# A change to a kernel

A Trainium2 kernel in Tile. Each change is traced through the code before it is run; then its result is given, and at the end why.

## The inputs

From the reference program:

~~~python
D_MODEL = 1024
BATCH = 1
SEQ = 512
DEPTH = 1
SSM_GROUP = 16
SSM_WIDTH = D_MODEL // 2
SSM_GROUPS = SSM_WIDTH // SSM_GROUP
SSM_STATE = 64
CONV_WIDTH = D_MODEL
CONV_K = 3
D_FF = 4 * D_MODEL
NORM_EPS = 1e-6
DT_MIN = 1e-3
DT_MAX = 1e-1
SPLIT_SIZES = (SSM_WIDTH, CONV_WIDTH, CONV_WIDTH, CONV_WIDTH, D_MODEL, D_MODEL)
IN_COLS = sum(SPLIT_SIZES)
SPLIT_POINTS = tuple(int(v) for v in np.cumsum(SPLIT_SIZES)[:-1])
CTX_LEN = 256
GRID_W = 64
MIX_W = D_MODEL
F_W = MIX_W // 2
F_GROUPS = 4
F_GROUP_W = F_W // F_GROUPS
DN_W = MIX_W - F_W
DN_HEADS = 4
DK = DN_W // DN_HEADS
DV = DN_W // DN_HEADS
QK_W = DN_HEADS * DK
V_W = DN_HEADS * DV
CONV_CH = 2 * QK_W + V_W
W_IN = F_W + CONV_CH + V_W + 4 * DN_HEADS
CHUNK = 64
N_GROUPS = 4
EXPERTS_PER_GROUP = 8
N_EXPERTS = N_GROUPS * EXPERTS_PER_GROUP
TOP_K = 2
D_EXPERT = D_MODEL // 2
MOE_BLOCK = 128
EPS = 1e-6
_drawn_inputs = setup_inputs
def setup_inputs(seed=0):
    out = dict(first_inputs(seed))
    for name, value in second_inputs(seed + 1).items():
        if name != "x":
            out[name + "_2"] = value
    return out
def setup_inputs(seed=0):
    import zlib
    import numpy as np
    out = dict(_drawn_inputs(seed))
    spreads = {}
    factors = {'lam_re': 64.0,
     'lam_im': 30.208,
     'log_dt': 28.752,
     'ssm_b_re': 39.779,
     'ssm_b_im': 31.544,
     'ssm_c_re': 38.712,
     'ssm_c_im': 40.552,
     'conv_b': 4.546,
     'norm_mlp_g': 2.725,
     'ctx_2': 5.347,
     'c_ctx_2': 8.0,
     'b_mod_2': 4.131,
     'norm1_g_2': 7.313,
     'onorm_g_2': 8.0,
     'norm2_g_2': 4.418,
     'b_group_2': 8.0,
     'b_router_2': 25.938,
     'final_g_2': 8.456}
    for name, (base, spread) in spreads.items():
        noise = np.random.default_rng([zlib.crc32(name.encode()), seed]).standard_normal(out[name].shape)
        drawn = base * np.exp(spread * noise) if base else spread * noise
        out[name] = __import__('jax').numpy.asarray(drawn.astype(out[name].dtype))
    for name, factor in factors.items():
        out[name] = (out[name] * factor).astype(out[name].dtype)
    return out
~~~

## The kernel

This version passes the check below. Parts that the changes do not touch are left out, as marked.

~~~python
import math
import numpy as np
from contextlib import ExitStack
import concourse.bass as bass
from concourse import mybir
F32 = mybir.dt.float32
F32R = mybir.dt.float32r
BF16 = mybir.dt.bfloat16
I32 = mybir.dt.int32
AF = mybir.ActivationFunctionType
ALU = mybir.AluOpType
PSUM = bass.MemoryType.PSUM
P = 128
D = 1024
T = 512
KD = D // P
MAGIC = 1.5 * 2.0 ** 23
FILL = 1
NW = 12
INLINE = 3
def f(t):
    return t.bitcast(F32)
def consts_np():
# ... lines 24 to 30 left out
    same = (p[:, None] // 64) == (p[None, :] // 64)
# ... lines 32 to 42 left out
    parts["ab"] = np.tile(np.concatenate([np.arange(32) * 16, np.arange(16)]), (P, 1))
    parts["iota"] = np.tile(np.arange(T), (P, 1))
# ... lines 45 to 50 left out
    def cs(num, den):
        a = 2 * np.pi * ((num % den).astype(np.float64)) / den
        return np.cos(a).astype(f32), np.sin(a).astype(f32)
# ... lines 54 to 64 left out
CONSTS, COFF = consts_np()
class Kern:
    def __init__(self, tc, es, ins):
        self.tc, self.nc, self.es, self.ins = tc, tc.nc, es, ins
        self.n = 0
        self.fillers = []
    def nm(self, s):
        self.n += 1
        return f"{s}_{self.n}"
    def pool(self, name, bufs=1, space=None, es=None, **kw):
        es = es or self.es
        if space is None:
            return es.enter_context(self.tc.tile_pool(name=name, bufs=bufs, **kw))
        return es.enter_context(self.tc.tile_pool(name=name, bufs=bufs, space=space, **kw))
    def fill(self, n=1):
        for _ in range(n):
            while self.fillers:
                try:
                    next(self.fillers[0])
                    break
                except StopIteration:
                    self.fillers.pop(0)
    def drain_fillers(self):
        while self.fillers:
            self.fill()
    def weights(self, w, r0, kt, c0, cols):
        nc = self.nc
        W = self.wp.tile([P, 8, 256], F32, tag="w", bufs=2, name=self.nm("w"))
        nc.sync.dma_start(
            W[:, :kt, :cols], w[r0:r0 + kt * P, c0:c0 + cols].rearrange("(k p) c -> p k c", p=P))
        for c in range(0, cols, P):
            H = self.wp.tile([P, 8, P], F32R, tag="wh", bufs=2, name=self.nm("wh"))
            L = self.wp.tile([P, 8, P], F32R, tag="wl", bufs=2, name=self.nm("wl"))
            nc.scalar.copy(H[:, :kt], W[:, :kt, c:c + P])
            self.lsub.tensor_sub(L[:, :kt], W[:, :kt, c:c + P], f(H[:, :kt]))
            yield H, L
    def acc3(self, ps, H, L, aH, aL, kt, sl=slice(None)):
        nc = self.nc
        for k in range(kt):
            nc.tensor.matmul(ps, H[:, k], aH[:, k, sl], start=(k == 0), stop=False)
            nc.tensor.matmul(ps, H[:, k], aL[:, k, sl], start=False, stop=False)
        for k in range(kt):
            nc.tensor.matmul(ps, L[:, k], aH[:, k, sl], start=False, stop=(k == kt - 1))
    def dense(self, w, aH, aL, consume, c0, ncols, r0=0, kt=8, fill=0):
        m = 0
        for c in range(c0, c0 + ncols, 256):
            for H, L in self.weights(w, r0, kt, c, 256):
                ps = self.pp.tile([P, T], F32, tag="acc", bufs=3, name=self.nm("acc"))
                self.acc3(ps, H, L, aH, aL, kt)
                consume(m, ps)
                m += 1
                self.fill(fill)
    def split(self, src, H, L):
        self.nc.scalar.copy(H, src)
        self.nc.vector.tensor_sub(L, src, f(H))
    def rsqrt(self, out, v, w, q, scale, eps):
        V = self.nc.vector
        V.tensor_scalar(w, v, scale, eps, op0=ALU.mult, op1=ALU.add)
        V.tensor_scalar(out.bitcast(I32), w.bitcast(I32), -0.5, 1597463007.0, op0=ALU.mult, op1=ALU.add)
        for _ in range(3):
            V.tensor_mul(q, out, out)
            V.scalar_tensor_tensor(q, q, -0.5, w, op0=ALU.mult, op1=ALU.mult)
            V.scalar_tensor_tensor(out, q, 1.5, out, op0=ALU.add, op1=ALU.mult)
    def sums(self, out, sq, nt):
        for t in range(nt):
            self.nc.tensor.matmul(out[:, t:t + 1], sq[:, t * P:(t + 1) * P], self.ones[:, 0:1], start=True, stop=True,
                                  skip_group_check=True)
    def spread(self, ps, r, nt):
        nc = self.nc
        pt = self.pp.tile([P, T], F32, tag="tp", bufs=1, name=self.nm("tp"))
        nc.tensor.transpose(pt[:nt, :P], r, self.ident)
        rt = self.cp.tile([4, P], F32, tag="rt", bufs=2, name=self.nm("rt"))
        nc.vector.tensor_copy(rt[:nt], pt[:nt, :P])
        for t in range(nt):
            nc.tensor.matmul(ps[:, t * P:(t + 1) * P], self.ident[:nt, t:t + 1].broadcast_to([nt, P]), rt[:nt],
                             start=True, stop=True, skip_group_check=True)
    def small4(self, n=4):
        return [self.cp.tile([P, n], F32, tag=f"sm{n}{i}", bufs=2, name=self.nm("sm")) for i in range(3)]
    def exp_small(self, pool, out, x, shape, tag):
        nc = self.nc
        k = pool.tile(shape, F32, tag=tag + "k", name=self.nm("ek"))
        r = pool.tile(shape, F32, tag=tag + "r", name=self.nm("er"))
        x0 = pool.tile(shape, F32, tag=tag + "x", name=self.nm("ex"))
        ki = pool.tile(shape, I32, tag=tag + "i", name=self.nm("ei"))
# ... lines 149 to 166 left out
    def setup(self):
# ... lines 168 to 175 left out
        pk = self.cp.tile([P, ins["c_pack"].shape[1]], F32, name="pk")
        nc.scalar.dma_start(pk, ins["c_pack"])
        self.c = {k: pk[:, o:o + n] for k, (o, n) in COFF.items()}
        self.ident = self.c["ident"]
        self.ones = self.cp.tile([P, P], F32, name="ones")
# ... lines 181 to 183 left out
        rows = [("b_in", 44), ("norm_mix_g", 8), ("conv_b", 8), ("conv_w", 24), ("norm_mlp_g", 8),
                ("norm_final_g", 8), ("ssm_d", 4)]
        vr = tp.tile([P, P], F32, name="vr")
        nc.vector.memset(vr, 0.0)
        self.v = {}
        vt = self.cp.tile([P, P], F32, name="vt")
# ... lines 190 to 200 left out
        lr = tp.tile([32, P], F32, name="lr")
# ... lines 202 to 205 left out
        self.lam = self.cp.tile([P, 32], F32, name="lam")
        pt = self.pp.tile([P, T], F32, tag="tp", bufs=1, name=self.nm("tp"))
# ... lines 208 to 211 left out
        self.wr = self.cp.tile([P, 8, 36], F32, name="wr")
        self.br = self.cp.tile([P, 36], F32, name="br")
# ... lines 214 to 216 left out
    def transpose(self, out, in_, eng=None):
        nc = self.nc
        pt = self.pp.tile([P, T], F32, tag="tp", bufs=1, name=self.nm("tp"))
        nc.tensor.transpose(pt[:, :P], in_, self.ident)
        (eng or nc.vector).tensor_copy(out, pt[:, :P])
    def load_rows(self, ap, tag, pool=None):
        xt = (pool or self.ap_).tile([P, 4, D], F32, tag=tag, name=self.nm("xt"))
        for t in range(4):
            (self.nc.sync, self.nc.scalar)[t % 2].dma_start(xt[:, t], ap[t * P:(t + 1) * P, :])
        return xt
    def to_cols(self, xt, take):
        for k in range(KD):
            pt = self.pp.tile([P, T], F32, tag="acc", bufs=3, name=self.nm("acc"))
            for t in range(4):
                self.nc.tensor.transpose(pt[:, t * P:(t + 1) * P], xt[:, t, k * P:(k + 1) * P], self.ident)
            take(k, pt)
    def load_x(self, ap):
        nc = self.nc
        ss, rr, rw, rq = (self.cp.tile([P, 4], F32, name="x" + n) for n in ("ss", "rr", "rw", "rq"))
        xt = self.load_rows(ap, "D")
        for t in range(4):
            sq = self.a2.tile([P, D], F32, tag="F", name=f"sq{t}")
            nc.scalar.activation(sq, xt[:, t], AF.Square, accum_out=ss[:, t:t + 1])
        self.rsqrt(rr, ss, rw, rq, 1.0 / D, 1e-6)
        xn = self.ap_.tile([P, 4, D], F32, tag="E", name="xn")
# ... lines 242 to 244 left out
        def take(k, pt):
            nc.scalar.activation(self.aH[:, k], pt, AF.Copy, scale=g[:, k:k + 1])
            nc.vector.scalar_tensor_tensor(
                self.aL[:, k], pt, g[:, k:k + 1], f(self.aH[:, k]), op0=ALU.mult, op1=ALU.subtract)
        self.to_cols(xn, take)
    def s5_prep(self, kp, sp):
        nc, ins = self.nc, self.ins
        S = [P, 16]
        def t(tag):
            return sp.tile(S, F32, tag=tag, name=self.nm(tag))
# ... lines 255 to 260 left out
        V = nc.vector
# ... lines 262 to 308 left out
        ph = sp.tile(S, F32R, name="phh")
# ... lines 310 to 313 left out
        FS = [P, 16, 48]
        fa = kp.tile(FS, F32, name="fa")
        fb = sp.tile(FS, F32, name="fb")
# ... lines 317 to 322 left out
        self.fa, self.mag = fa, kp.tile(S, F32, name="magk")
        V.tensor_copy(self.mag, mag)
        bw = sp.tile([P, 2, 16, 16], F32, name="bw")
# ... lines 326 to 328 left out
        bd = sp.tile([P, 2, 16, 32], F32, name="bd")
        nc.gpsimd.memset(bd, 0.0)
        BS = [P, 16, 16]
        m1 = sp.tile(BS, F32, name="m1")
        m2 = sp.tile(BS, F32, name="m2")
# ... lines 334 to 341 left out
        self.bbT = kp.tile([P, 2, 4, P], F32, name="bbT")
        self.ccT = kp.tile([P, 2, 4, P], F32, name="ccT")
# ... lines 344 to 347 left out
        cw = sp.tile([P, 2, 4, 64], F32, name="cw")
# ... lines 349 to 351 left out
        for i in range(2):
            for j4 in range(4):
                cd = sp.tile([P, P], F32, tag="cd", bufs=2, name=self.nm("cd"))
# ... lines 355 to 358 left out
    def s5(self, sp, u, zH, zL):
        nc = self.nc
        V, G = nc.vector, nc.gpsimd
        S = [P, T]
        def t(tag, bufs=1):
            return sp.tile(S, F32, tag=tag, bufs=bufs, name=self.nm(tag))
        st = {}
        for j in range(16):
# ... lines 367 to 379 left out
            for i in range(2):
                b = self.pp.tile(S, F32, tag="q", bufs=4, name=self.nm("bu"))
# ... lines 382 to 406 left out
            if j % 4 == 3:
                i4 = j // 4
                y = self.pp.tile(S, F32, tag="q", bufs=4, name=self.nm("y"))
# ... lines 410 to 420 left out
    def block1(self):
        nc, ins = self.nc, self.ins
        V, A = nc.vector, nc.scalar
        B = [P, KD, T]
# ... lines 425 to 428 left out
        self.aH = ap_.tile(B, F32R, tag="B", name="xH")
        self.aL = ap_.tile(B, F32R, tag="C", name="xL")
        self.halfpi = self.cp.tile([P, 1], F32, name="halfpi")
# ... lines 432 to 441 left out
        u = a2.tile([P, 4, T], F32, tag="U", name="u")
        def take_u(m, ps):
            A.activation(u[:, m], ps, AF.Identity, bias=b_in[:, m:m + 1])
        self.dense(w_in, xH, xL, take_u, 0, 512)
        zz = a2.tile([P, 2, 4, T], F32R, tag="Z", name="zz")
# ... lines 447 to 449 left out
        cH = ap_.tile(B, F32R, tag="D", name="cH")
        cL = ap_.tile(B, F32R, tag="E", name="cL")
        cw, cb = self.v["conv_w"], self.v["conv_b"]
        cv = self.pool("cv", es=es)
        vps = [cv.tile([P, T + 2], F32, name=f"vp{i}") for i in range(2)]
        for vp in vps:
            V.memset(vp[:, :2], 0.0)
        for i in range(0, 8, 2):
            st = {}
            def take_cg(m, ps):
                g = cv.tile([P, T], F32, tag="cg", bufs=3, name=self.nm("cg"))
                A.activation(g, ps, AF.Identity, bias=b_in[:, 12 + i + m:13 + i + m])
                st[m] = g
            def take_val(m, ps):
                ch = i + m
                vp = vps[m]
                V.scalar_tensor_tensor(vp[:, 2:], ps, b_in[:, 20 + ch:21 + ch], st[m], op0=ALU.add, op1=ALU.mult)
                c = cv.tile([P, T], F32, tag="cg", bufs=3, name=self.nm("cc"))
                V.tensor_scalar(c, vp[:, 2:], cw[:, 16 + ch:17 + ch], cb[:, ch:ch + 1], op0=ALU.mult, op1=ALU.add)
                V.scalar_tensor_tensor(c, vp[:, 1:T + 1], cw[:, 8 + ch:9 + ch], c, op0=ALU.mult, op1=ALU.add)
                V.scalar_tensor_tensor(c, vp[:, 0:T], cw[:, ch:ch + 1], c, op0=ALU.mult, op1=ALU.add)
                st[m] = c
            def take_bg(m, ps):
                ch = i + m
                c = st[m]
                V.scalar_tensor_tensor(c, ps, b_in[:, 4 + ch:5 + ch], c, op0=ALU.add, op1=ALU.mult)
                self.split(c, cH[:, ch], cL[:, ch])
# ... lines 477 to 479 left out
        yb = a2.tile(B, F32, tag="F", name="yb")
        def take_yb(m, ps):
            A.copy(yb[:, m], ps)
        self.dense(ins["w_conv_out"][0], cH, cL, take_yb, 0, D, fill=1)
        self.drain_fillers()
        def take_gc(m, ps):
            s = cv.tile([P, T], F32, tag="cg", bufs=3, name=self.nm("sg"))
            A.activation(s, ps, AF.Sigmoid, bias=b_in[:, 36 + m:37 + m])
            V.tensor_mul(yb[:, m], yb[:, m], s)
# ... lines 489 to 491 left out
        lp = tp = self.pool("late", es=aes)
        ya = lp.tile(B, F32, tag="G", name="ya")
        st = {}
        def take_gb(m, ps):
            s = tp.tile([P, T], F32, tag="sg", bufs=2, name=self.nm("sg"))
            A.activation(s, ps, AF.Sigmoid)
            st[m] = s
        for i in range(0, 8, 2):
            def take_ga(m, ps):
                V.tensor_mul(ya[:, i + m], ps, st[m])
            self.dense(ins["w_glu_b"][0], zH, zL, take_gb, i * P, 256, kt=4)
            self.dense(ins["w_glu_a"][0], zH, zL, take_ga, i * P, 256, kt=4)
        mH = ap_.tile(B, F32R, tag="D", name="mH")
        mL = ap_.tile(B, F32R, tag="E", name="mL")
        def take_gs(m, ps):
            s = tp.tile([P, T], F32, tag="sg", bufs=2, name=self.nm("sg"))
            A.activation(s, ps, AF.Sigmoid, bias=b_in[:, 28 + m:29 + m])
            V.tensor_mul(s, s, ya[:, m])
            V.tensor_add(s, s, yb[:, m])
            self.split(s, mH[:, m], mL[:, m])
        self.dense(w_in, xH, xL, take_gs, 3584, D)
        self.s0p = self.pool("s0p", es=self.wes, side="right")
        self.S0 = self.s0p.tile([P, 8, P], F32, name="S0")
        self.hp = hp = self.pool("hp", es=self.wes, side="right")
        self.hT = hT = hp.tile(B, F32, tag="hT", name="hT")
        self.sqa = hp.tile([P, T], F32, tag="sq", bufs=3, name="sqa")
        self.sqb = hp.tile([P, T], F32, tag="sq", bufs=3, name="sqb")
        self.to_cols(self.load_rows(ins["x"][0], "Z", a2), lambda k, pt: A.copy(hT[:, k], pt))
        gH = ap_.tile(B, F32R, tag="B", name="gH")
        gL = ap_.tile(B, F32R, tag="C", name="gL")
        sq = self.sqa
        g = self.v["norm_mlp_g"]
        def take_h(m, ps):
            V.tensor_add(hT[:, m], ps, hT[:, m])
            A.activation(gH[:, m], hT[:, m], AF.Copy, scale=g[:, m:m + 1])
            V.scalar_tensor_tensor(gL[:, m], hT[:, m], g[:, m:m + 1], f(gH[:, m]), op0=ALU.mult, op1=ALU.subtract)
            if m == 0:
                A.activation(sq, hT[:, m], AF.Square)
            else:
                s = tp.tile([P, T], F32, tag="sg", bufs=2, name=self.nm("sg"))
                A.activation(s, hT[:, m], AF.Square)
                V.tensor_add(sq, sq, s)
# ... lines 534 to 537 left out
        v2 = tp.tile([P, T], F32, name="v2")
        xp = self.pool("ctxk", es=fes)
        self.fillers.append(self.ctx_path(xp))
        gF = self.v["norm_final_g"]
        for gi in range(4):
            fH = ap_.tile(B, F32R, tag="D", name=self.nm("fH"))
            fL = ap_.tile(B, F32R, tag="E", name=self.nm("fL"))
            def take_f(m, ps):
                r = tp.tile([P, T], F32, tag="sg", bufs=2, name=self.nm("sg"))
                A.activation(r, ps, AF.Relu)
                V.tensor_mul(r, r, r)
                self.split(r, fH[:, m], fL[:, m])
            self.dense(ins["w_ff1"][0], gH, gL, take_f, gi * D, D, fill=FILL)
            if gi == 0:
                ps = self.pp.tile([P, T], F32, tag="acc", bufs=3, name=self.nm("acc"))
                nc.tensor.matmul(ps, self.ones, sq, start=True, stop=True)
                w = tp.tile([P, T], F32, tag="sg", bufs=2, name=self.nm("sg"))
                V.tensor_scalar(w, ps, 1.0 / D, 1e-6, op0=ALU.mult, op1=ALU.add)
                V.reciprocal(v2, w)
            def take_o(m, ps):
                s = tp.tile([P, T], F32, tag="sg", bufs=2, name=self.nm("sg"))
                V.tensor_mul(s, ps, v2)
                V.tensor_add(hT[:, m], hT[:, m], s)
                if gi == 3:
                    for dst, sc in ((self.sqa, 1.0), (self.sqb, gF[:, m:m + 1])):
                        if m == 0:
                            A.activation(dst, hT[:, m], AF.Square, scale=sc)
                        else:
                            s = tp.tile([P, T], F32, tag="sg", bufs=2, name=self.nm("sg"))
                            A.activation(s, hT[:, m], AF.Square, scale=sc)
                            V.tensor_add(dst, dst, s)
# ... lines 569 to 571 left out
        bes.close()
    def bview(self, a, shape):
        return a.broadcast_to(shape)
    def setup2(self, tp):
        nc, ins = self.nc, self.ins
        cp = self.cp
        vr = tp.tile([P, P], F32, name="vr2")
        vt = cp.tile([P, P], F32, name="vt2")
# ... lines 580 to 589 left out
        gw = tp.tile([P, 8, 16], F32, name="gw")
        nc.scalar.dma_start(gw, ins["w_in_2"][0][:, 2560:2576].rearrange("(k p) c -> p k c", p=P))
        self.gwH = cp.tile([P, 8, 16], F32R, name="gwH")
        self.gwL = cp.tile([P, 8, 16], F32R, name="gwL")
        self.split(gw, self.gwH, self.gwL)
        self.dtb = cp.tile([P, 8], F32, name="dtb")
        self.ea = cp.tile([P, 8], F32, name="ea")
        al = tp.tile([P, 8], F32, name="al")
# ... lines 598 to 600 left out
        self.eps = cp.tile([P, 1], F32, name="eps")
        nc.vector.memset(self.eps, 1e-6)
        self.id8 = cp.tile([8, 8], F32R, name="id8")
        nc.scalar.copy(self.id8, self.ident[:8, :8])
        self.modT = cp.tile([P, 2, 48], F32, name="modT")
    def mod(self):
        nc, ins = self.nc, self.ins
        with ExitStack() as es:
            mp = self.pool("mod", es=es)
            cv = mp.tile([16, P], F32, name="cv")
# ... lines 611 to 613 left out
            pt = self.pp.tile([P, T], F32, tag="tp", bufs=1, name=self.nm("tp"))
            nc.tensor.transpose(pt[:, :16], cv, self.ident[:16, :16])
            cT = mp.tile([P, 8, 32], F32, name="cT")
            nc.vector.memset(cT, 0.0)
            nc.vector.tensor_copy(cT[:, :, 0:2], pt[:, :16].rearrange("p (v k) -> p k v", v=2))
            bm = mp.tile([P, 3, 512], F32, name="bm")
# ... lines 620 to 625 left out
            for n in range(3):
                ps = self.pp.tile([P, T], F32, tag="q", bufs=4, name=self.nm("mod"))
                for k in range(8):
                    W = self.wp.tile([P, 8, 256], F32, tag="w", bufs=2, name=self.nm("w"))
# ... lines 630 to 637 left out
                rows = mp.tile([P, 512], F32, tag="rows", bufs=1, name=self.nm("rows"))
# ... lines 639 to 642 left out
                pt = self.pp.tile([P, T], F32, tag="tp", bufs=1, name=self.nm("tp"))
# ... lines 644 to 650 left out
    def gates(self, dp, aH, aL, nt):
        nc = self.nc
        V, A = nc.vector, nc.scalar
        S = [P, nt, 8]
        n = nt * P
        ps = self.pp.tile([P, T], F32, tag="acc", bufs=3, name=self.nm("acc"))
        self.acc3(ps[:16, :n], self.gwH, self.gwL, aH, aL, KD)
        gt = dp.tile([16, n], F32, tag="m", name=self.nm("gt"))
        A.copy(gt, ps[:16, :n])
        pt = self.pp.tile([P, T], F32, tag="tp", bufs=1, name=self.nm("tp"))
# ... lines 661 to 663 left out
        def t_(n):
            return dp.tile(S, F32, tag=n, name=self.nm(n))
# ... lines 666 to 671 left out
        A.activation(e, e, AF.Ln, bias=1.0)
        V.scalar_tensor_tensor(g, gx, 0.0, e, op0=ALU.max, op1=ALU.add)
        V.tensor_tensor(g, g, self.ea.unsqueeze(1).broadcast_to(S), op=ALU.mult)
        V.tensor_scalar(g, g, -1.0, None, op0=ALU.mult)
        return beta, g
    def delta(self, dp, nt, kT, k_tok, v_tok, beta, g, qT, Sb, fresh, E, oT):
        nc = self.nc
        V, A, M = nc.vector, nc.scalar, nc.tensor
        n = nt * P
        HT = 4 * nt
        W = HT * 64
        banks = W // 512
        hpb = 4 // banks
        def t_(tag, shape, dt=F32, bufs=1):
            return dp.tile(shape, dt, tag=tag, bufs=bufs, name=self.nm(tag))
        def q_(name):
            return self.pp.tile([P, T], F32, tag="q", bufs=4, name=self.nm(name))
# ... lines 689 to 705 left out
        pt = self.pp.tile([P, T], F32, tag="tp", bufs=1, name=self.nm("tp"))
# ... lines 707 to 713 left out
        Z = t_("Z", [P, 8, nt, 64])
# ... lines 715 to 732 left out
        A.activation(Zf, Zf, AF.Exp, scale=-1.0)
# ... lines 734 to 758 left out
        NI = 2 * HT
# ... lines 760 to 786 left out
        D = {0: x1[:, :HT], 1: x2[:, HT:NI]}
        Dt = {0: x2[:, :HT], 1: x1[:, HT:NI]}
        Pq = {0: Pq[:, :HT], 1: Pq[:, HT:NI]}
        U = t_("U", [P, 2, HT, 64])
# ... lines 791 to 823 left out
        UW = t_("m", [P, 2, HT, 64])
        for d in range(2):
            u4 = U[:, d].rearrange("p (h t) j -> p h t j", t=nt)
            def sc(a):
                return a[:, :, 4 * d:4 * d + 4].rearrange("p t h -> p h t").unsqueeze(3).broadcast_to([P, 4, nt, 64])
# ... lines 829 to 854 left out
        S = None if fresh else Sb[0]
# ... lines 856 to 863 left out
        for r in range(nch):
            fc = {0: r, 1: nch - 1 - r}
            es = esr[:, r]
            vn = self.pp.tile([P, T], F32, tag="tp", bufs=1, name=self.nm("vn"))
# ... lines 868 to 925 left out
            S = Sn
            yield
    def l2(self, sq, a, n, scale):
        nc = self.nc
        nt = n // P
        nc.scalar.activation(sq, a, AF.Square)
        ps = self.pp.tile([P, T], F32, tag="tp", bufs=1, name=self.nm("tp"))
        self.sums(ps, sq, nt)
        r, w, q = (x[:, :nt] for x in self.small4())
        self.rsqrt(r, ps[:, :nt], w, q, 1.0, 1e-6)
        pb = self.pp.tile([P, T], F32, tag="q", bufs=4, name=self.nm("bc"))
        self.spread(pb, r, nt)
        nc.vector.scalar_tensor_tensor(a, a, scale, pb[:, :n], op0=ALU.mult, op1=ALU.mult)
    def tok(self, src, dst, nt, h):
        nc = self.nc
        pt = self.pp.tile([P, T], F32, tag="tp", bufs=1, name=self.nm("tp"))
        for t in range(nt):
            nc.tensor.transpose(pt[:, t * P:(t + 1) * P], src[:, t * P:(t + 1) * P], self.ident)
        nc.scalar.copy(dst[:, :, h], pt[:, :nt * P].rearrange("p (t e) -> p t e", e=P))
    def ctx_path(self, xp):
        nc, ins = self.nc, self.ins
        V, A = nc.vector, nc.scalar
        n, nt = 256, 2
        yield from self.mod()
        kT = xp.tile([P, 4, n], F32, tag="kT", name="ckT")
        k_tok = xp.tile([P, nt, 4, P], F32, tag="kt", name="ckt")
        v_tok = xp.tile([P, nt, 4, P], F32, tag="vt", name="cvt")
        gp = xp
        ces = ExitStack()
        xp = self.pool("ctx", es=ces)
        cx = xp.tile([P, 2, D], F32, tag="cx", name="cx")
        nc.sync.dma_start(cx, ins["ctx_2"][0].rearrange("(t p) d -> p t d", p=P))
        ss, rr, rw, rq = (gp.tile([P, 2], F32, name="c" + n) for n in ("ss", "rr", "rw", "rq"))
        for t in range(2):
            sq = xp.tile([P, D], F32, tag="csq", name=self.nm("csq"))
# ... lines 961 to 964 left out
        G = gp.tile([P, 8], F32, name="gctx")
        V.tensor_scalar(G, self.modT[:, 1, 8:16], 1.0, None, op0=ALU.add)
        V.tensor_mul(G, G, self.v["norm1_g_2"])
        hH = xp.tile([P, KD, n], F32R, tag="hH", name="chH")
        hL = xp.tile([P, KD, n], F32R, tag="hL", name="chL")
        yield
        for k in range(KD):
            pt = self.pp.tile([P, T], F32, tag="tp", bufs=1, name=self.nm("tp"))
            for t in range(nt):
                nc.tensor.transpose(pt[:, t * P:(t + 1) * P], cx[:, t, k * P:(k + 1) * P], self.ident)
            y = xp.tile([P, n], F32, tag="cy", bufs=2, name=self.nm("cy"))
# ... lines 976 to 980 left out
        pads = [xp.tile([P, n + 2], F32, name=f"cpad{i}") for i in range(2)]
# ... lines 982 to 984 left out
        for h in range(8):
            if h % 2 == 0:
                wg = self.weights(ins["w_in_2"][0], 0, 8, 1024 + h * P, 256)
            H, L = next(wg)
            ps = self.pp.tile([P, T], F32, tag="acc", bufs=3, name=self.nm("acc"))
# ... lines 990 to 992 left out
            o = xp.tile([P, n], F32, tag="cy", bufs=2, name=self.nm("cy"))
            def tap(i):
                j = (3 + i) * 12 + 4 + h
                return cw[:, j:j + 1]
# ... lines 997 to 999 left out
            if h < 4:
                A.activation(kT[:, h], o, AF.Silu)
                sq = xp.tile([P, n], F32, tag="cy", bufs=2, name=self.nm("csq"))
# ... lines 1003 to 1011 left out
        with ExitStack() as des:
            dp = self.pool("cdl", es=des)
            E = dp.tile([P, 8, n], F32, name="cE")
            S1 = dp.tile([P, 8, P], F32, name="cS1")
            yield from self.delta(dp, nt, kT, k_tok, v_tok, beta, g, None, (self.S0, S1), True, E, None)
    def x_path(self):
        nc, ins = self.nc, self.ins
        V, A, M, Q = nc.vector, nc.scalar, nc.tensor, nc.gpsimd
        B = [P, KD, T]
        nt = 4
        hT, hp = self.hT, self.hp
        xp = self.pool("xp", es=self.wes, side="right")
# ... lines 1024 to 1027 left out
        x2d = self.dr.tile([P, KD, T], F32, name="x2d")
        self.lsub = Q
        def y_():
            return hp.tile([P, T], F32, tag="sq", bufs=3, name=self.nm("y"))
        def acc_():
            return self.pp.tile([P, T], F32, tag="acc", bufs=3, name=self.nm("acc"))
        G = self.cp.tile([P, 8], F32, name="gx")
# ... lines 1035 to 1041 left out
        e_ = self.cp.tile([P, 4], F32, name="e12")
# ... lines 1043 to 1049 left out
        xH = xp.tile(B, F32R, tag="B", name="hxH")
        xL = xp.tile(B, F32R, tag="C", name="hxL")
# ... lines 1052 to 1066 left out
        kT = dp.tile([P, 4, T], F32, tag="kT", name="kT")
        qT = dp.tile([P, 4, T], F32, tag="qT", name="qT")
        k_tok = dp.tile([P, nt, 4, P], F32, name="ktok")
        v_tok = dp.tile([P, nt, 4, P], F32, name="vtok")
        pad = dp.tile([P, 10, 66], F32, tag="pad", name="pad")
        Q.memset(pad, 0.0)
        def conv(tile_i, ps, out):
            pv = ps.rearrange("p (a b) -> p a b", b=64)
            o = out.rearrange("p (a b) -> p a b", b=64)
            A.copy(pad[:, 1:9, 1:65], pv)
            c = 4 * 12 + tile_i
            A.activation(o, pv, AF.Copy, scale=cw[:, c:c + 1])
            for i in range(3):
                for j in range(3):
                    if i == j == 1:
                        continue
                    c = (3 * i + j) * 12 + tile_i
                    V.scalar_tensor_tensor(o, pad[:, i:i + 8, j:j + 64], cw[:, c:c + 1], o, op0=ALU.mult, op1=ALU.add)
        def take_k(m, ps):
            y = y_()
            conv(4 + m, ps, y)
            A.activation(kT[:, m], y, AF.Silu)
            self.l2(y, kT[:, m], T, 1.0)
            self.tok(kT[:, m], k_tok, nt, m)
        def take_q(m, ps):
            y = y_()
            conv(m, ps, y)
            A.activation(qT[:, m], y, AF.Silu)
            self.l2(y, qT[:, m], T, P ** -0.5)
        def take_v(m, ps):
            y = y_()
            conv(8 + m, ps, y)
            A.activation(y, y, AF.Silu)
            self.tok(y, v_tok, nt, m)
        self.dense(w, xH, xL, take_k, 1024, 512)
        beta, g = self.gates(dp, xH, xL, nt)
        E = hp.tile([P, 8, T], F32, tag="hT", name="E")
        S1 = dp.tile([P, 8, P], F32, tag="pad", name="S1")
        late = {}
        def oT_():
            late["o"] = dp.tile([P, 4, T], F32, tag="qT", name="oT")
            return late["o"]
        gen = self.delta(dp, nt, kT, k_tok, v_tok, beta, g, qT, (self.S0, S1), False, E, oT_)
        def run(mark=None):
            for x in gen:
                if x is not None and x == mark:
                    return
# ... lines 1114 to 1118 left out
        zd = dp.tile([P, 4, T], F32, tag="z", name="sz")
        def take_z(m, ps):
            A.activation(zd[:, m], ps, AF.Silu)
        self.dense(w, xH, xL, take_z, 2048, 512)
        fT = dp.tile([P, 4, T], F32, tag="kT", name="fT")
        self.dense(w, xH, xL, lambda m, ps: A.copy(fT[:, m], ps), 0, 512)
        mxF = xp.tile([P, 2, 4, T], F32R, tag="mixF", name="mixF")
        mF, mFl = mxF[:, 0], mxF[:, 1]
        dB = xp.tile([P, 2, 2048], F32R, tag="B", name="dftB")
        dC = xp.tile([P, 4096], F32R, tag="C", name="dftC")
        c1H, c1L = dC[:, 0:256], dC[:, 256:512]
        eH, eL = dC[:, 512:1024], dC[:, 1024:1536]
        FH, FL = (dC[:, o:o + 1024].rearrange("p (a b) -> p a b", b=256) for o in (1536, 2560))
        d2H, d2L = (dB[:, i].rearrange("p (a b c d) -> p a b c d", a=2, b=2, c=2) for i in range(2))
        Wd = self.wp.tile([P, 8, 256], F32, tag="w", bufs=2, name=self.nm("w"))
        nc.sync.dma_start(Wd.rearrange("p a b -> p (a b)"), ins["c_dft2"])
        self.split(Wd.rearrange("p a b -> p (a b)"), dB[:, 0], dB[:, 1])
        Wd = self.wp.tile([P, 8, 256], F32, tag="w", bufs=2, name=self.nm("w"))
        nc.sync.dma_start(Wd[:, 0], ins["c_dft1"])
        self.split(Wd[:, 0], c1H, c1L)
        for m in range(4):
# ... lines 1140 to 1144 left out
            for b in range(2):
# ... lines 1146 to 1152 left out
                pv = p1.rearrange("p (a b) -> p a b", b=256)
                A.copy(FH[:, 2 * b:2 * b + 2], pv)
                V.tensor_sub(FL[:, 2 * b:2 * b + 2], pv, f(FH[:, 2 * b:2 * b + 2]))
            p2 = acc_()
# ... lines 1157 to 1172 left out
        h3 = xp.tile(B, F32, tag="B", name="h3")
        nc.scalar.dma_start(h3, x2d)
        def take_1(m, ps):
            V.scalar_tensor_tensor(h3[:, m], ps, mx[:, 16 + m:17 + m], h3[:, m], op0=ALU.mult, op1=ALU.add)
        self.dense(ins["w_out_2"][0], mF, mFl, take_1, 0, D, kt=4)
        oT = late["o"]
        mxO = xp.tile([P, 2, 4, T], F32R, tag="C", name="mixO")
        mO, mOl = mxO[:, 0], mxO[:, 1]
        on = self.v["onorm_g_2"]
        ps = self.pp.tile([P, T], F32, tag="tp", bufs=1, name=self.nm("tp"))
# ... lines 1183 to 1189 left out
        for h in range(4):
            pb = self.pp.tile([P, T], F32, tag="q", bufs=4, name=self.nm("bc"))
# ... lines 1192 to 1196 left out
        hs = [t[:, k] for t in (rp.tile([P, 4, T], F32, tag=f"h3{i}", name=f"h3s{i}") for i in "ab") for k in range(4)]
        sq = rp.tile([P, T], F32, name="sqo")
        def take_2(m, ps):
            V.scalar_tensor_tensor(hs[m], ps, mx[:, 16 + m:17 + m], h3[:, m], op0=ALU.mult, op1=ALU.add)
            if m == 0:
                A.activation(sq, hs[m], AF.Square)
            else:
                s = y_()
                A.activation(s, hs[m], AF.Square)
                V.tensor_add(sq, sq, s)
        self.dense(ins["w_out_2"][0], mO, mOl, take_2, 0, D, r0=512, kt=4)
        self.acc = rp.tile([P, 4, D], F32, name="x3")
        for t in range(4):
            for hf in range(2):
                ps = self.pp.tile([P, T], F32, tag="q", bufs=4, name=self.nm("x3"))
                for k in range(4):
                    M.transpose(ps[:, k * P:(k + 1) * P], hs[4 * hf + k][:, t * P:(t + 1) * P], self.ident)
                A.copy(self.acc[:, t, 512 * hf:512 * hf + 512], ps)
        ps = acc_()
        self.sums(ps, sq, nt)
# ... lines 1217 to 1220 left out
        G2 = self.cp.tile([P, 8], F32, name="gm")
        V.tensor_scalar(G2, mx[:, 32:40], 1.0, None, op0=ALU.add)
        V.tensor_mul(G2, G2, self.v["norm2_g_2"])
        xm = rp.tile(B, F32, tag="xm", name="xmT")
        for k in range(KD):
            V.tensor_mul(xm[:, k], hs[k], pb)
            A.activation(xm[:, k], xm[:, k], AF.Identity, scale=G2[:, k:k + 1], bias=mx[:, 24 + k:25 + k])
        self.wes.close()
        self.route(xm)
    def route(self, xm):
        nc, ins = self.nc, self.ins
        V, A, M = nc.vector, nc.scalar, nc.tensor
        rp = self.rp
        self.rank = rp.tile([P, 4, 32], F32, name="rank")
        self.vals = vals = rp.tile([P, 4, 16, 4], F32R, name="vals")
        self.toks = rp.tile([P, 4, 2], F32R, name="toks")
        self.extra = rp.tile([1, 33], I32, name="extra")
        self.xmd = self.dr.tile([T + 1, D], F32, name="xmd")
        es = ExitStack()
        self.ew = self.pool("ew", reuse_waits="tile")
        xp = self.pool("rtmp", es=es, side="right")
        one, tri = xp.tile([P, P], BF16, name="oneb"), xp.tile([P, P], BF16, name="trib")
        V.tensor_copy(one, self.ones)
        V.tensor_copy(tri, self.c["triS"])
        lt_ps = self.pp.tile([P, T], F32, tag="q", bufs=4, name="lt")
        for k in range(KD):
            M.matmul(lt_ps[:36], self.wr[:, k], xm[:, k], start=(k == 0), stop=(k == KD - 1))
        lt = xp.tile([36, T], F32, name="lts")
        A.copy(lt, lt_ps[:36])
        lg_ps = self.pp.tile([P, T], F32, tag="tp", bufs=1, name="lg")
        for t in range(4):
            M.transpose(lg_ps[:, 36 * t:36 * t + 36], lt[:, t * P:(t + 1) * P], self.ident[:36, :36])
        for t in range(4):
            row = xp.tile([P, D], F32, tag="row", bufs=4, name=self.nm("row"))
            for hf in range(2):
                ps = self.pp.tile([P, T], F32, tag="acc", bufs=3, name=self.nm("acc"))
                for k in range(4):
                    M.transpose(ps[:, k * P:(k + 1) * P], xm[:, 4 * hf + k, t * P:(t + 1) * P], self.ident)
                cs = slice(512 * hf, 512 * hf + 512)
                A.copy(row[:, cs], ps)
            nc.scalar.dma_start(self.xmd[t * P:(t + 1) * P, :], row)
        zr = xp.tile([1, D], F32, name="zr")
# ... lines 1263 to 1265 left out
        def t_(*shape, dt=F32):
            cnt[0] += 1
            return xp.tile([P, *shape], dt, name=f"rt{cnt[0]}")
        L = t_(4, 36)
        V.tensor_tensor(L, lg_ps[:, :144].rearrange("p (t c) -> p t c", c=36),
                        self.br.unsqueeze(1).broadcast_to([P, 4, 36]), op=ALU.add)
        X = mybir.AxisListType.X
        iota = self.c["iota"]
        def bc(a, n):
            return a.unsqueeze(2).broadcast_to([P, 4, n])
        def first_max(a, n):
            m, q, pm, oh = t_(4), t_(4, n), t_(4), t_(4, n)
            V.tensor_reduce(m, a, axis=X, op=ALU.max)
            V.tensor_tensor(q, a, bc(m, n), op=ALU.is_equal)
            V.scalar_tensor_tensor(q, q, -100.0, iota[:, :n].unsqueeze(1).broadcast_to([P, 4, n]),
                                   op0=ALU.mult, op1=ALU.add)
            V.tensor_reduce(pm, q, axis=X, op=ALU.min)
            V.tensor_tensor(oh, q, bc(pm, n), op=ALU.is_equal)
            return m, oh
        def softmax(a, m, n):
            e, s = t_(4, n), t_(4)
            V.tensor_tensor(e, a, bc(m, n), op=ALU.subtract)
            A.activation(e, e, AF.Exp)
            V.tensor_reduce(s, e, axis=X, op=ALU.add)
            V.reciprocal(s, s)
            V.tensor_tensor(e, e, bc(s, n), op=ALU.mult)
            return e
        def pick(e, oh, n):
            q, s = t_(4, n), t_(4)
            V.tensor_mul(q, e, oh)
            V.tensor_reduce(s, q, axis=X, op=ALU.add)
            return s
# ... lines 1298 to 1309 left out
        _, o2 = first_max(e2, 8)
        oh12, mk = t_(4, 8), t_(4, 32, dt=BF16)
        def spread(a, b):
            V.tensor_tensor(a.rearrange("p t (g e) -> p t g e", g=4), ogB, b.unsqueeze(2).broadcast_to(S4), op=ALU.mult)
# ... lines 1314 to 1316 left out
        rk = self.pp.tile([P, T], F32, tag="q", bufs=4, name="rk")
        M.matmul(rk[:, :128], tri, mk, start=True, stop=False, skip_group_check=True)
        for n in (3, 2, 1):
            M.matmul(rk[:, 32 * (4 - n):128], one, mk[:, :n], start=False, stop=(n == 1), skip_group_check=True)
        for t in range(4):
            M.matmul(rk[0:1, 128:160], one[:, 0:1], mk[:, t], start=(t == 0), stop=(t == 3), skip_group_check=True)
        V.scalar_tensor_tensor(self.rank, rk[:, :128].rearrange("p (t e) -> p t e", e=32), 1.0, mk,
                               op0=ALU.add, op1=ALU.mult)
# ... lines 1325 to 1354 left out
    def moe(self, out):
        nc, ins, tc = self.nc, self.ins, self.tc
        V, A, M = nc.vector, nc.scalar, nc.tensor
        X = mybir.AxisListType.X
        mp = self.pool("moe", reuse_waits="tile")
        wp = self.ew
        pp = self.pool("mps", space=PSUM)
# ... lines 1362 to 1364 left out
        r1 = self.rp.tile([P, 2, D], F32, tag="h3a", name="moe1")
        yr = self.rp.tile([P, 2, D], F32R, tag="h3b", name="moey")
        r2 = self.rp.tile([P, 4, D], F32, tag="xm", name="moe2")
        m5, fg, yH, yL = r1[:, 0], r1[:, 1], yr[:, 0], yr[:, 1]
        def t_(tag, shape, dt=F32, bufs=1):
            return mp.tile(shape, dt, tag=tag, bufs=bufs, name=self.nm(tag))
        def p_(tag, bufs):
            return pp.tile([P, 512], F32, tag=tag, bufs=bufs, name=self.nm(tag))
        def expert(i):
            return i % 4 * 8 + i // 4
        def load(i):
            e = expert(i)
            ts = []
            for w, k0, n in ((wu, 0, 4), (wg, 0, 4), (wu, 4, 4), (wg, 4, 4), (wd, 0, 2), (wd, 2, 2)):
                tl = wp.tile([P, 2048], F32, tag="ew", bufs=NW, name=self.nm("ew"))
                nc.sync.dma_start(tl.rearrange("p (k c) -> p k c", k=n),
                                  w[e, k0 * P:(k0 + n) * P].rearrange("(k p) c -> p k c", p=P))
                ts.append(tl.rearrange("p (k c) -> p k c", k=n))
            return ts
        def onehot(p):
            oh = t_("oh", [P, 4, P], F32R, bufs=2)
            V.tensor_tensor(oh.rearrange("p t (e s) -> p t e s", e=2), iota[:, :64].unsqueeze(1).unsqueeze(1).broadcast_to([P, 4, 2, 64]),
                            self.rank[:, :, expert(2 * p):expert(2 * p) + 9:8].unsqueeze(3).broadcast_to([P, 4, 2, 64]),
                            op=ALU.is_equal)
            return oh
        def per_slot(oh, v):
            pw = p_("cb", 3)
            for t in range(4):
                M.matmul(pw[:, :v.shape[-1]], oh[:, t], v[:, t], start=(t == 0), stop=(t == 3))
            return pw
        def indices(oh, tag):
            pw = per_slot(oh, self.toks)
            idxf, idx = t_("idf" + tag, [P, 1], bufs=4), t_("idx" + tag, [P, 1], I32, bufs=4)
            V.tensor_scalar(idx, pw[:, 0:1], float(T), None, op0=ALU.add)
            V.tensor_scalar(idxf, pw[:, 0:1], float(T), None, op0=ALU.add)
            return idxf, idx
        def weights(p, oh):
            pw = per_slot(oh, self.vals[:, :, p])
            wsl = t_("wsl", [P, 1], bufs=4)
            for i in range(2):
                hs = slice(64 * i, 64 * i + 64)
                V.tensor_reduce(wsl[hs], pw[hs, 2 * i:2 * i + 2], axis=X, op=ALU.add)
            return wsl
        def fetch(p, oh):
            idxf, idx = indices(oh, "")
            xt = r2[:, p % 2]
            gather(xt, idx)
            return xt, idxf
        def columns(p):
            xt = lists[p][0]
            xs = r2[:, 2 + p % 2].rearrange("p (k s) -> p k s", k=8)
            for hf in range(2):
                ps = p_("xt", 2)
                for k in range(4):
                    kk = 4 * hf + k
                    M.transpose(ps[:, k * P:(k + 1) * P], xt[:, kk * P:(kk + 1) * P], self.ident)
                A.copy(xs[:, 4 * hf:4 * hf + 4], ps.rearrange("p (k s) -> p k s", k=4))
            return xs
        def gate_up(ws, xs, s0, x=""):
            gu = p_("gu", 1)
            for k in range(8):
                for j in range(2):
                    M.matmul(gu[64 * j:64 * j + 64], xs[:, k, s0:s0 + 64], ws[2 * (k // 4) + j][:, k % 4],
                             start=(k == 0), stop=(k == 7), tile_position=(0, 64 * j), skip_group_check=True)
            sg = t_("sg" + x, [64, 512])
            A.activation(sg, gu[64:], AF.Silu)
            hid = t_("hid" + x, [64, 512])
            V.tensor_mul(hid, gu[:64], sg)
            return hid
        def hidden(hid, x=""):
            pt = p_("tr", 1)
            for q in range(4):
                M.transpose(pt[:, q * 64:(q + 1) * 64], hid[:, q * P:(q + 1) * P], self.ident[:64, :64])
            hT = t_("hT" + x, [P, 4, 64], bufs=1 if x else 2)
            V.tensor_copy(hT, pt[:, :256].rearrange("p (k s) -> p k s", k=4))
            return hT
        def down(ws, hT, wsl, yH, yL, i):
            rows = slice(64 * i, 64 * i + 64)
            dn = p_("dn", 1)
            for q in range(4):
                for j in range(2):
                    M.matmul(dn[64 * j:64 * j + 64], hT[:, q], ws[4 + q // 2][:, q % 2, 512 * j:512 * j + 512],
                             start=(q == 0), stop=(q == 3), tile_position=(0, 64 * j), skip_group_check=True)
            for j in range(2):
                cs = slice(512 * j, 512 * j + 512)
                y = t_("y", [P, 512], bufs=2)[rows]
                V.scalar_tensor_tensor(y, dn[64 * j:64 * j + 64], wsl, m5[rows, cs], op0=ALU.mult, op1=ALU.mult)
                A.copy(yH[rows, cs], y)
                V.tensor_sub(yL[rows, cs], y, f(yH[rows, cs]))
        def combine(oT, y, ns, ts):
            yH, yL = y
            for j in range(2):
                cs = slice(512 * j, 512 * j + 512)
                for t in ts:
                    ps = p_("cb", 3)
                    M.matmul(ps, oT[:ns, t * P:(t + 1) * P], yH[:ns, cs], start=True, stop=False)
                    M.matmul(ps, oT[:ns, t * P:(t + 1) * P], yL[:ns, cs], start=False, stop=True)
                    V.tensor_add(acc[:, t, cs], acc[:, t, cs], ps)
        def places(rank, o, tag=""):
            oh = t_("oh1" + tag, [P, 4, P], F32R)
            if o:
                rk = t_("rk1" + tag, [P, 4, 1])
                V.tensor_scalar(rk, rank, -float(o), None, op0=ALU.add)
                rank = rk
            V.tensor_tensor(oh.rearrange("p t (r s) -> p t r s", r=4), iota[:, :32].unsqueeze(1).unsqueeze(1).broadcast_to([P, 4, 4, 32]),
                            rank.unsqueeze(2).broadcast_to([P, 4, 4, 32]), op=ALU.is_equal)
            return oh
        def spots(i, oh, tag=""):
            idxf, idx = indices(oh, "1" + tag)
            pw = per_slot(oh, self.vals[:, :, i // 2])
            w1 = t_("w1" + tag, [P, 1], bufs=4)
            c = 2 * (i % 2)
            V.tensor_reduce(w1, pw[:, c:c + 2], axis=X, op=ALU.add)
            return w1, idxf, idx
        def gather(xt, idx):
            nc.gpsimd.indirect_dma_start(
                out=xt, out_offset=None, in_=self.xmd,
                in_offset=bass.IndirectOffsetOnAxis(ap=idx, axis=0))
        def block(ws, w1, idxf, xt, r):
            ps = p_("xt", 2)
            for k in range(8):
                M.transpose(ps[:, 32 * k:32 * k + 32], xt[r:r + 32, k * P:k * P + P], self.ident[r:r + 32, r:r + 32])
            xs = t_("xs1", [P, 8, 32])
            V.tensor_copy(xs, ps[:, :256].rearrange("p (k s) -> p k s", k=8))
            oT = t_("oT1", [64, T], F32R)
            V.tensor_scalar(oT, iota[:64], idxf[:64], None, op0=ALU.is_equal)
            gu = p_("cb", 3)
            for k in range(8):
                for o in range(4):
                    j, c = divmod(o, 2)
                    M.matmul(gu[32 * o:32 * o + 32, :256], xs[:, k], ws[2 * (k // 4) + j][:, k % 4, 256 * c:256 * c + 256],
                             start=(k == 0), stop=(k == 7), tile_position=(0, 32 * o), skip_group_check=True)
            sg, hid = t_("sg1", [64, 256]), t_("hid1", [64, 256])
            A.activation(sg, gu[64:, :256], AF.Silu)
            V.tensor_mul(hid, gu[:64, :256], sg)
            pt = p_("xt", 2)
            for h in range(2):
                M.transpose(pt[:, h * 64:h * 64 + 64], hid[:, h * P:h * P + P], self.ident[:64, :64])
            hT = t_("hT1", [P, 4, 32])
            V.tensor_copy(hT.rearrange("p (c h) s -> p h c s", h=2), pt[:, :P].rearrange("p (h c s) -> p h c s", h=2, c=2))
# ... lines 1505 to 1533 left out
        def lower(e, ws, hT, y):
            down(ws, hT, wsl[e // 2][64 * (e % 2):64 * (e % 2) + 64], *y, e % 2)
        def more(p):
            xt = t_("xt1", [64, D], bufs=2)
            res = []
            for i in (2 * p, 2 * p + 1):
                e, r = expert(i), 32 * (i % 2)
                w1, idxf, idx = spots(i, places(self.rank[:, :, e:e + 1], 64))
                nx = nc.values_load(self.extra[0:1, e:e + 1], engines=[mybir.EngineType.Pool], min_val=0, max_val=14)
                with tc.If(nx > 0):
                    gather(xt[r:r + 32], idx[:32])
                res.append((w1, idxf, xt, r))
            return res
        def length(i):
            e = expert(i)
            return nc.values_load(self.extra[0:1, e:e + 1], engines=engs, min_val=0, max_val=14)
        def longer(i, ws, nx, w1, idxf, xt, r):
            e = expert(i)
            with ExitStack() as ies:
                ies.enter_context(tc.If(nx > 0))
                block(ws, w1, idxf, xt, r)
                for b in range(1, INLINE):
                    ies.enter_context(tc.If(nx > b))
                    further(i, ws, places(self.rank[:, :, e:e + 1], 64 + 32 * b, "i"), xt, r)
        def further(i, ws, oh, xt, r):
            w1, idxf, idx = spots(i, oh, "i")
            gather(xt[r:r + 32], idx[:32])
            block(ws, w1, idxf, xt, r)
# ... lines 1562 to 1595 left out
        V.tensor_scalar(oT, iota, lists[15][1], None, op0=ALU.is_equal)
# ... lines 1597 to 1612 left out
        ss, rr, rw, rq = (mp.tile([P, 4], F32, name="f" + n) for n in ("ss", "rr", "rw", "rq"))
# ... lines 1614 to 1621 left out
    def run(self, out):
        self.ppes = ExitStack()
        self.es.enter_context(self.ppes)
        self.dr = self.pool("dram", space=bass.MemoryType.DRAM)
        self.mod5 = self.dr.tile([1, D], F32, name="mod5")
        self.setup()
        self.block1()
        self.x_path()
        self.ppes.close()
        self.moe(out)
_INS = ["x", "norm_mix_g", "w_in", "b_in", "lam_re", "lam_im", "log_dt", "ssm_b_re", "ssm_b_im", "ssm_c_re",
# ... lines 1633 to 1636 left out
_OUT = (1, T, D)
def build(tc, ins, out):
    with ExitStack() as es:
        Kern(tc, es, ins).run(out)
def kernel(**inputs):
# ... lines 1642 to 1648 left out
    for name, a in data.items():
        arrays[f"in_{name}_dram"] = a
        ins[name] = nc.dram_tensor(f"in_{name}_dram", a.shape, mybir.dt.from_np(a.dtype), kind="ExternalInput").ap()
    out = nc.dram_tensor("out_0_dram", _OUT, F32, kind="ExternalOutput").ap()
# ... lines 1653 to 1657 left out
~~~

## The check

Each version is built for the chip and then run in the instruction-level simulator with its race detector on. The run must end, and the outputs must be finite and agree with the reference within bounds. A version can fail by a data race, a semaphore race, a deadlock, NaN or inf, wrong values, a read of memory that it has not written, or a refusal by the build. The simulator fills memory that was never written with NaN and refuses most reads of bytes that still belong to an earlier tile. Tile gives a tile its slot at its first write; tiles of one tag take their slots in the order in which the code first writes them, while other ready work may be reordered; a deadlock over slots is found when the kernel is built. The race detector takes semaphore waits and drains, with what follows from them, as order. Queue order serves between TensorE's matmuls and transposes, except in the row-tile case below; on another engine it does not order a compute instruction's write after an earlier compute instruction's read, whatever the distance. It also counts as data races, when nothing orders them, two engines on one PSUM bank and 32-partition quadrant, reads included; two matmuls from different row tiles of one tiling mode into one bank and quadrant; and two Pool instructions in which different Q7 cores both read or both write the same 16 partitions, the cores being counted from each operand's start partition. A wait on an engine's compute instruction covers its earlier compute instructions. Most reads of SBUF or PSUM bytes last written under another tensor's name are refused, padding included.

## Change 1, to the kernel above

~~~diff
--- before.py
+++ after.py
@@ -1238,18 +1238,23 @@
         self.xmd = self.dr.tile([T + 1, D], F32, name="xmd")
         es = ExitStack()
         self.ew = self.pool("ew", reuse_waits="tile")
+        self.lp = self.pool("lists")
         xp = self.pool("rtmp", es=es, side="right")
         one, tri = xp.tile([P, P], BF16, name="oneb"), xp.tile([P, P], BF16, name="trib")
         V.tensor_copy(one, self.ones)
         V.tensor_copy(tri, self.c["triS"])
         lt_ps = self.pp.tile([P, T], F32, tag="q", bufs=4, name="lt")
         for k in range(KD):
-            M.matmul(lt_ps[:36], self.wr[:, k], xm[:, k], start=(k == 0), stop=(k == KD - 1))
-        lt = xp.tile([36, T], F32, name="lts")
-        A.copy(lt, lt_ps[:36])
+            for h in range(2):
+                M.matmul(lt_ps[64 * h:64 * h + 36, :256], self.wr[:, k], xm[:, k, 256 * h:256 * h + 256], start=(k == 0),
+                         stop=(k == KD - 1), tile_position=(0, 64 * h), skip_group_check=True)
+        lt = xp.tile([P, 256], F32, name="lts")
+        for h in range(2):
+            A.copy(lt[64 * h:64 * h + 36], lt_ps[64 * h:64 * h + 36, :256])
         lg_ps = self.pp.tile([P, T], F32, tag="tp", bufs=1, name="lg")
         for t in range(4):
-            M.transpose(lg_ps[:, 36 * t:36 * t + 36], lt[:, t * P:(t + 1) * P], self.ident[:36, :36])
+            rows = slice(64 * (t // 2), 64 * (t // 2) + 36)
+            M.transpose(lg_ps[:, 36 * t:36 * t + 36], lt[rows, t % 2 * P:t % 2 * P + P], self.ident[rows, rows])
         for t in range(4):
             row = xp.tile([P, D], F32, tag="row", bufs=4, name=self.nm("row"))
             for hf in range(2):
@@ -1366,8 +1371,8 @@
         yr = self.rp.tile([P, 2, D], F32R, tag="h3b", name="moey")
         r2 = self.rp.tile([P, 4, D], F32, tag="xm", name="moe2")
         m5, fg, yH, yL = r1[:, 0], r1[:, 1], yr[:, 0], yr[:, 1]
-        def t_(tag, shape, dt=F32, bufs=1):
-            return mp.tile(shape, dt, tag=tag, bufs=bufs, name=self.nm(tag))
+        def t_(tag, shape, dt=F32, bufs=1, pool=mp):
+            return pool.tile(shape, dt, tag=tag, bufs=bufs, name=self.nm(tag))
         def p_(tag, bufs):
             return pp.tile([P, 512], F32, tag=tag, bufs=bufs, name=self.nm(tag))
         def expert(i):
@@ -1382,7 +1387,7 @@
                 ts.append(tl.rearrange("p (k c) -> p k c", k=n))
             return ts
         def onehot(p):
-            oh = t_("oh", [P, 4, P], F32R, bufs=2)
+            oh = t_("oh", [P, 4, P], F32R, 2, self.lp)
             V.tensor_tensor(oh.rearrange("p t (e s) -> p t e s", e=2), iota[:, :64].unsqueeze(1).unsqueeze(1).broadcast_to([P, 4, 2, 64]),
                             self.rank[:, :, expert(2 * p):expert(2 * p) + 9:8].unsqueeze(3).broadcast_to([P, 4, 2, 64]),
                             op=ALU.is_equal)
@@ -1394,7 +1399,7 @@
             return pw
         def indices(oh, tag):
             pw = per_slot(oh, self.toks)
-            idxf, idx = t_("idf" + tag, [P, 1], bufs=4), t_("idx" + tag, [P, 1], I32, bufs=4)
+            idxf, idx = t_("idf" + tag, [P, 1], F32, 4, self.lp), t_("idx" + tag, [P, 1], I32, 4, self.lp)
             V.tensor_scalar(idx, pw[:, 0:1], float(T), None, op0=ALU.add)
             V.tensor_scalar(idxf, pw[:, 0:1], float(T), None, op0=ALU.add)
             return idxf, idx
~~~

### Trace

1. The hunks, in the order of the diff.
- `route`: a new SBUF pool `self.lp = self.pool("lists")`, opened between `self.ew` and `xp`.
- `route`: the logit matmuls split into two token halves, written to `lt_ps[64*h:64*h+36, :256]` (tag "q") with `tile_position=(0, 64*h)`.
- `route`: `lt` goes from [36, 512] to [128, 256] and is filled by two ScalarE copies.
- `route`: the four transposes into `lg_ps` (tag "tp") read `lt[rows, ...]` and `self.ident[rows, rows]`.
- `moe`: `t_` gains a `pool` argument with default `mp`.
- `onehot`: tag "oh", F32R, 2 bufs, moves to `self.lp`.
- `indices`: tags "idf"+tag and "idx"+tag, 4 bufs, move to `self.lp`.

2. The split matmuls, operands. `self.wr[:, k]` is [128, 36] and `xm[:, k, 256*h:256*h+256]` is [128, 256], both starting at partition 0.
- k=0, h=0: partitions 0..35, columns 0..255, tokens 0..255, start=True.
- k=0, h=1: partitions 64..99, columns 0..255, tokens 256..511, start=True.
- k=4: both halves accumulate. k=7: both stop.
The Trainium skill, "TensorE: Matmul & The Clock Gate", requires the tile position to match the start partitions, the row from the SBUF operands and the column from the PSUM output. Row 0 with column 0 or 64 matches. Each output is 256 fp32, 1 KiB, inside one bank.

3. Does the start of h=1 clear the written-bits of the h=0 group? A start clears the bank on the quadrants that the matmul writes. With 36 partitions, h=0 covers partitions 0..63 (quadrants 0, 1) and h=1 covers 64..127 (quadrants 2, 3). The sets are disjoint, so at k=1 each group finds its own bits set and adds. Both halves use row tile 0, so the row-tile rule of the check is not touched, and queue order serves between them.

4. The copies. `A.copy(lt[0:36], lt_ps[0:36, :256])` and `A.copy(lt[64:100], lt_ps[64:100, :256])` read exactly the regions written in step 2. Source and destination start on the same partition, 0 or 64. Could copy h=0 read the bank while TensorE still writes h=1? Copy h=0 touches quadrants 0 and 1 and depends on the k=7, h=0 matmul; the last h=1 matmul writes quadrants 2 and 3. A conflict needs the same bank and quadrant, which these two do not share. Copy h=1 depends on k=7, h=1, the last matmul into the tile.

5. What the transposes read.
- t=0: `rows` = 0:36, columns 0:128, tokens 0..127.
- t=1: `rows` = 0:36, columns 128:256, tokens 128..255.
- t=2: `rows` = 64:100, columns 0:128, tokens 256..383.
- t=3: `rows` = 64:100, columns 128:256, tokens 384..511.
`t % 2 * P` parses as `(t % 2) * P`, giving 0, 128, 0, 128. The token order equals the old `t * P`. Partitions 36..63 and 100..127 of `lt` are never written, and none of the four reads reaches them. `self.ident[64:100, 64:100]` is a diagonal block, which is a 36×36 identity if `ident` is the 128×128 identity; its lines in `consts_np` are left out. The values fed to `L` are therefore the same logits as before.

6. Where the transposes write. `lg_ps = self.pp.tile([P, T], F32, tag="tp", bufs=1, name="lg")` is 512 fp32 per partition, 2 KiB, one bank. The outputs are columns 0:36, 36:72, 72:108 and 108:144, each on 128 partitions because the input has 128 columns. All four quadrants of that one bank are written by every transpose. Disjoint columns keep the data apart, and nothing accumulates, so the written-bits do no harm.

7. Which row tile does each transpose occupy? A transpose is a matmul, and its row position is the start partition of its SBUF operands. Before the change all four started at partition 0. Now t=0 and t=1 start at partition 0, and t=2 and t=3 start at partition 64. All four have 36 rows and the same shape, hence one tiling mode. So t=1 and t=2 are writes from different row tiles into the same bank and the same quadrants. The Trainium skill, "PSUM — Partial Sum Buffer", states that different row tiles may not access one bank at the same time, that software must synchronise them, and that such a pair raises the collision error or gives wrong sums.

8. Does a wait order t=2 after t=1? t=2 waits on copy h=1. That copy waits on the matmuls into `lt_ps`, all issued before t=0, so it says nothing about t=0 or t=1. No instruction stands between the four transposes on TensorE. `lg_ps` is first read by `V.tensor_tensor(L, lg_ps[:, :144]...)`, after all four. Tile gives two TensorE instructions on one bank queue order only, and the check says queue order does not serve across row tiles. Should the scheduler place other ready work, such as the `ps` transposes of `xm`, between them, their waits concern "acc" slots and ScalarE copies of `row`. Such a wait would have to cover t=1 as well, and likely none between them does. The pair (t=1, t=2) is unordered in the detector's terms.

9. Does existing code contradict this? `block` transposes `xt[r:r+32, ...]` with `self.ident[r:r+32, r:r+32]`, r = 0 or 32. Each call takes a fresh `ps = p_("xt", 2)` and uses one r for all eight transposes, so one tile sees one row tile. The operand form with a nonzero start is in use there, at 32 rows; 36 rows from partition 64 end at partition 99, inside a 64-row tile. The new loop is the only printed place that mixes two row starts in one PSUM tile.

10. The pool move. `self.lp` is entered on `self.es`, before `xp`, which is on the right side with its own `es`, and before `mp`, so it is open throughout `moe`. The positional call `t_("oh", [P, 4, P], F32R, 2, self.lp)` fills dt, bufs and pool in signature order. Bufs stay at 2 and 4, so slot rotation is unchanged. "oh" takes 2 × 2 KiB plus the small index tags, moved out of `mp` and live during `route` too, while `lt` shrinks from 2 KiB to 1 KiB per partition. The SBUF total cannot be formed from the printed lines.

11. `lists` lacks `reuse_waits="tile"`, which `moe` has. Index tiles "idx1" are read by `gather` inside `tc.If(nx > 0)`. No finding rests on what the option changes. Each tile is still written by `V.tensor_scalar` or `V.tensor_tensor` before its first read.

12. Weighing. Steps 2 to 5 close on printed lines. A build refusal for space, for the 36-row operand at partition 64, or over the missing pool option is possible but not shown. The fault of steps 7 and 8 is met in `route`, before any use of `lists`. The forecast is a data race: transposes from row tiles 0 and 64 into the one bank of `lg_ps`.

Verdict before the run: it fails with a data race (chance of passing: 10 in 100).

### Result

The version failed with a data race.

~~~text
PsumBankConflict: PSUM bank conflict (core 0): PE WRITE(lg_9884) and the earlier PE WRITE(lg_9884) both use PSUM bank 0, partitions 0-31, and nothing orders them: the earlier instruction is PE instruction #5544 and engine PE is only synchronized with PE instructions through #5536. PSUM collision: two Tensor Engine matmuls from different row tiles (stationary operands at SBUF partitions 0 and 64, tiling mode 64x128) write the same PSUM bank quadrant (partitions 0-127 and 0-127) without ordering. The PE array runs different row tiles of one tiling mode concurrently; on trn2 this is NRT error 1004 (PSUM_COLLISION) at 4 or more fp32 columns per matmul and silently wrong sums at 1-2 columns.
Prior Instruction I-9886 :  PE Matmult out=[dt.float32@lg_9884_set+36:[[512, 128], [1, 36]]] in=[dt.float32@pk_67_set:[[1466, 36], [1, 36]], dt.float32@lts_9881_set+128:[[256, 36], [1, 128]]] start_tensor_calc=True stop_tensor_calc=True is_transpose=True tile_size=(64, 128) tile_position=(0, 0) 
Current Instruction I-9887 :  PE Matmult wait:S[Activation_49]>=677 out=[dt.float32@lg_9884_set+72:[[512, 128], [1, 36]]] in=[dt.float32@pk_67_set+93888:[[1466, 36], [1, 36]], dt.float32@lts_9881_set+16384:[[256, 36], [1, 128]]] start_tensor_calc=True stop_tensor_calc=True is_transpose=True tile_size=(64, 128) tile_position=(64, 0) 
~~~

## Trying a fix

Steps 7 and 8 found this: `I-9886` is t=1 at row tile 0 and `I-9887` is t=2 at row tile 64, mode 64x128, both into `lg_9884`; PE is synchronized only through #5536, before #5544. Each row tile needs its own PSUM bank.

~~~diff
--- before.py
+++ after.py
@@ -1252,8 +1252,9 @@
         for h in range(2):
             A.copy(lt[64 * h:64 * h + 36], lt_ps[64 * h:64 * h + 36, :256])
-        lg_ps = self.pp.tile([P, T], F32, tag="tp", bufs=1, name="lg")
+        lg_ps = [self.pp.tile([P, T], F32, tag=tag, bufs=b, name="lg" + tag) for tag, b in (("tp", 1), ("q", 4))]
         for t in range(4):
             rows = slice(64 * (t // 2), 64 * (t // 2) + 36)
-            M.transpose(lg_ps[:, 36 * t:36 * t + 36], lt[rows, t % 2 * P:t % 2 * P + P], self.ident[rows, rows])
+            c = 36 * (t % 2)
+            M.transpose(lg_ps[t // 2][:, c:c + 36], lt[rows, t % 2 * P:t % 2 * P + P], self.ident[rows, rows])
         for t in range(4):
             row = xp.tile([P, D], F32, tag="row", bufs=4, name=self.nm("row"))
@@ -1273,6 +1274,7 @@
             return xp.tile([P, *shape], dt, name=f"rt{cnt[0]}")
         L = t_(4, 36)
-        V.tensor_tensor(L, lg_ps[:, :144].rearrange("p (t c) -> p t c", c=36),
-                        self.br.unsqueeze(1).broadcast_to([P, 4, 36]), op=ALU.add)
+        for h in range(2):
+            V.tensor_tensor(L[:, 2 * h:2 * h + 2], lg_ps[h][:, :72].rearrange("p (t c) -> p t c", c=36),
+                            self.br.unsqueeze(1).broadcast_to([P, 2, 36]), op=ALU.add)
         X = mybir.AxisListType.X
         iota = self.c["iota"]
~~~

Row tile 0 now writes only the "tp" bank and row tile 64 only a "q" bank, and the two adds fill all four token blocks of `L`. PSUM stays at eight banks, 3 + 4 + 1, and "q" holds `lt_ps` and the second logit tile with room left, so no deadlock is expected. The remaining risks are a left-out use of `lg_ps` and a later fault around the `lists` pool. Both look small. Chance of passing: 87 in 100.

The patched version passed the check.

The run confirms the cause and shows that the left-out lines need nothing else of `lg_ps`. It was not run on a chip. The patch cures the fault: one bank per row tile, with no order added. It keeps the whole change, at the price of one more "q" slot and a second VectorE add. "Each row tile needs its own PSUM bank" is too strong: a wait, or one row tile for all four transposes, would also serve.

## Why change 1 failed

The deciding rule is in the message and in the Trainium skill, "PSUM — Partial Sum Buffer": different row tiles must not write one bank quadrant together, and software has to order them. The two agree. The kernel before the change read `lt[:, t * P:(t + 1) * P]` from partition 0, one row tile, where queue order serves. By the skill, a chip would be harmed too, error 1004 at 4 or more fp32 columns, here 36 (not run).

The trace in hindsight. Steps 7 and 8 decided it, and both hold. Step 5 rested on left-out lines for `ident`; step 9's 64-row tile was an inference, confirmed by `tile_size=(64, 128)`. The build doubts of step 12 (space, the 36-row operand at partition 64, the missing pool option) are settled, since the failing version already reached simulation. The patched version keeps the split matmuls, the [128, 256] `lt` and `lists`, which settles steps 3, 4, 10 and 11 for the check; on a chip, not run.

To carry over. When a change makes TensorE transposes or matmuls read their SBUF operands from different start partitions, such as 0 and 64, list the PSUM bank and quadrants each one writes. Two from different row tiles of one tiling mode into one bank quadrant need a wait or an explicit drain between them, since queue order does not serve; separate banks, or one row tile for both, remove the conflict.
